# A change to a kernel

A Trainium2 kernel in Tile. Each change is traced through the code before it is run; then its result is given, and at the end why.

## The inputs

From the reference program:

~~~python
D_MODEL = 1024
BATCH = 1
SEQ = 1024
DEPTH = 1
PLE_DIM = 256
N_DIFF_HEADS = 8
DIFF_HEAD_DIM = 64
DIFF_V_DIM = 2 * DIFF_HEAD_DIM
N_RET_HEADS = 4
RET_KEY_DIM = 128
RET_VAL_DIM = 2 * RET_KEY_DIM
D_FF = 4 * D_MODEL
Q_BLOCK = 128
RET_CHUNK = 128
EPS = 1e-6
DIFF_QK_W = N_DIFF_HEADS * 2 * DIFF_HEAD_DIM
DIFF_V_W = N_DIFF_HEADS * DIFF_V_DIM
RET_QK_W = N_RET_HEADS * RET_KEY_DIM
RET_V_W = N_RET_HEADS * RET_VAL_DIM
IN_SPLITS = (DIFF_QK_W, DIFF_QK_W, DIFF_V_W,
             RET_QK_W, RET_QK_W, RET_V_W, RET_V_W,
             D_MODEL, D_MODEL)
D_IN = sum(IN_SPLITS)
kernel_name = "hybrid_diffattn_retention_gated_block"
_drawn_inputs = setup_inputs
def setup_inputs(seed: int = 0) -> dict:
    key = jax.random.key(seed)
    ks = jax.random.split(key, 24)
    f32 = jnp.float32
    nrm = lambda k, shape, s: (jax.random.normal(k, shape, f32) * s)
    gain = lambda k, shape: 1.0 + 0.02 * jax.random.normal(k, shape, f32)
    L = DEPTH
    return {
        "x": nrm(ks[0], (BATCH, SEQ, D_MODEL), 1.0),
        "p": nrm(ks[1], (DEPTH, BATCH, SEQ, PLE_DIM), 1.0),
        "g_mix": gain(ks[2], (L, D_MODEL)),
        "w_in": nrm(ks[3], (L, D_MODEL, D_IN), D_MODEL ** -0.5),
        "lam_q1": nrm(ks[4], (L, DIFF_HEAD_DIM), 0.1),
        "lam_k1": nrm(ks[5], (L, DIFF_HEAD_DIM), 0.1),
        "lam_q2": nrm(ks[6], (L, DIFF_HEAD_DIM), 0.1),
        "lam_k2": nrm(ks[7], (L, DIFF_HEAD_DIM), 0.1),
        "g_diff_sub": gain(ks[8], (L, DIFF_V_DIM)),
        "g_ret_sub": gain(ks[9], (L, N_RET_HEADS, RET_VAL_DIM)),
        "w_branch_diff": nrm(ks[10], (L, DIFF_V_W, D_MODEL), DIFF_V_W ** -0.5),
        "w_branch_ret": nrm(ks[11], (L, RET_V_W, D_MODEL), RET_V_W ** -0.5),
        "w_out": nrm(ks[12], (L, D_MODEL, D_MODEL), D_MODEL ** -0.5),
        "g_mlp": gain(ks[13], (L, D_MODEL)),
        "w_ff1": nrm(ks[14], (L, D_MODEL, D_FF), D_MODEL ** -0.5),
        "w_ff2": nrm(ks[15], (L, D_FF, D_MODEL), D_FF ** -0.5),
        "g_ple": gain(ks[16], (L, D_MODEL)),
        "w_ple_gate": nrm(ks[17], (L, D_MODEL, D_MODEL), D_MODEL ** -0.5),
        "w_ple": nrm(ks[18], (L, PLE_DIM, D_MODEL), PLE_DIM ** -0.5),
        "g_final": gain(ks[19], (D_MODEL,)),
    }
def setup_inputs(seed=0):
    import zlib
    import numpy as np
    out = dict(_drawn_inputs(seed))
    spreads = {}
    factors = {'g_mix': 2.93,
     'lam_k1': 4.391,
     'lam_q2': 4.605,
     'g_diff_sub': 178.721,
     'g_ret_sub': 75.953,
     'g_mlp': 10.022,
     'g_ple': 200.0,
     'g_final': 22.994,
     'p': 8.0,
     'w_ple_gate': 8.0,
     'w_ple': 8.0}
    for name, (base, spread) in spreads.items():
        noise = np.random.default_rng([zlib.crc32(name.encode()), seed]).standard_normal(out[name].shape)
        drawn = base * np.exp(spread * noise) if base else spread * noise
        out[name] = __import__('jax').numpy.asarray(drawn.astype(out[name].dtype))
    for name, factor in factors.items():
        out[name] = (out[name] * factor).astype(out[name].dtype)
    return out
~~~

## The kernel

This version passes the check below. Parts that the changes do not touch are left out, as marked.

~~~python
import math
from contextlib import ExitStack
import numpy as np
import concourse.bass as bass
import concourse.tile as tile
from concourse import mybir
from concourse._compat import with_exitstack
F32 = mybir.dt.float32
F32R = mybir.dt.float32r
AF = mybir.ActivationFunctionType
ALU = mybir.AluOpType
AX = mybir.AxisListType
PSUM = bass.MemoryType.PSUM
DRAM = bass.MemoryType.DRAM
P = 128
S = 1024
D = 1024
KT = D // P
ST = S // P
HALF = 512
HA = 8
HR = 4
DV = 256
DFF = 4096
DPLE = 256
EPS = 1e-6
LAM_INIT = 0.8 - 0.6 * math.exp(0.0)
C_QA, C_KA, C_VA, C_QR, C_KR, C_VR, C_GR, C_GA, C_GG = (
    0, 1024, 2048, 3072, 3584, 4096, 5120, 6144, 7168)
GAMMA = [1.0 - 2.0 ** (-5.0 - h) for h in range(HR)]
MASKED = -1e30
PLAN = ((2, 2, 2, 2, 2, 2, 1, 3),) * (HA - 1) + ((2, 2, 2, 2, 2, 2, 2, 8),)
LAST = 10
RET_FILL = (1, 4)
BANKS = {"mm": 2, "qk": 3, "sm": 2, "po": 1}
# ... lines 36 to 52 left out
def block_kernel(ctx: ExitStack, tc: tile.TileContext, t):
    nc = tc.nc
    count = [0]
    def uid(s):
        count[0] += 1
        return f"{s}_{count[0]}"
    big = ctx.enter_context(tc.tile_pool(name="big", bufs=1))
    small = ctx.enter_context(tc.tile_pool(name="small", bufs=1))
    pp = ctx.enter_context(tc.tile_pool(name="pp", bufs=2, space=PSUM))
    dram = ctx.enter_context(tc.tile_pool(name="dram", bufs=1, space=DRAM))
    def slot(tag, dt=F32, shape=(P, 2048), bufs=1):
        return big.tile(list(shape), dt, name=uid(tag), tag=tag, bufs=bufs)
    def bank(tag="mm"):
        return pp.tile([P, HALF], F32, name=uid(tag), tag=tag, bufs=BANKS[tag])
    def spill(name, *shape):
        return dram.tile([P, *shape], F32, name=name)
    def move(out, in_):
        nc.sync.dma_start(out=out.bitcast(F32), in_=in_.bitcast(F32))
# ... lines 71 to 80 left out
    x1_d = spill("x1_d", ST, D)
    u_d = spill("u_d", 7, DFF // 256, HALF)
    ident = small.tile([P, P], F32, name="ident")
    eps = small.tile([P, 1], F32, name="eps")
    mhalf = small.tile([P, 8], F32, name="mhalf")
    ones = small.tile([P, P], F32R, name="ones")
    gple = small.tile([P, KT], F32, name="gple")
    gret = small.tile([P, KT], F32, name="gret")
    gdif = small.tile([P, 1], F32, name="gdif")
    lam2 = small.tile([P, 4], F32, name="lam2")
    neglam = small.tile([P, 1], F32, name="neglam")
    def stat(n=1):
        return small.tile([P, 8], F32, name=uid("stat"), tag="stat", bufs=16)[:, 0:n]
    def split(src, hi, lo, scale=None):
        if scale is None:
            nc.scalar.copy(out=hi, in_=src)
            nc.vector.tensor_tensor(out=lo, in0=src, in1=hi.bitcast(F32), op=ALU.subtract)
        else:
            nc.scalar.activation(out=hi, in_=src, func=AF.Copy, scale=scale)
            nc.vector.scalar_tensor_tensor(
                out=lo, in0=src, scalar=scale, in1=hi.bitcast(F32), op0=ALU.mult, op1=ALU.subtract)
    def load_w(sources, tags=None):
        hi = slot(tags[0], F32R) if tags else slot("wh", F32R, bufs=2)
        lo = slot(tags[1], F32R) if tags else slot("wl", F32R, bufs=2)
        for i, src in enumerate(sources):
            raw = raw_tile()
            nc.sync.dma_start(out=raw.rearrange("p (a n) -> p a n", n=src.shape[-1]), in_=src)
            c = slice(i * 1024, (i + 1) * 1024)
            split(raw, hi[:, c], lo[:, c])
        return hi, lo
    def raw_tile():
        return slot("raw", F32, (P, 1024), bufs=3)
    def w_block(w, c0, n, k0, k1):
        return w[k0 * P:k1 * P, c0:c0 + n].rearrange("(kt p) n -> p kt n", p=P)
    def load_cols(w, c0):
        f = lambda a: a.rearrange("p (kt n) -> p kt n", n=256)
        hi, lo = load_w([w_block(w, c0, 256, 0, 4), w_block(w, c0, 256, 4, 8)])
        return f(hi), f(lo)
    def load_quad(w, quad, n0, tags=None):
        f = lambda a: a.rearrange("p (k n) -> p k n", k=4)
        hi, lo = load_w([w_block(w, n0, HALF, quad * 4 + k, quad * 4 + k + 2) for k in (0, 2)], tags)
        return f(hi), f(lo)
    def load_pair(w, r0, tags=None):
        f = lambda a: a.rearrange("p (k n) -> p k n", k=2)
        hi, lo = load_w([w_block(w, 0, D, r0 // P + k, r0 // P + k + 1) for k in (0, 1)], tags)
        return f(hi), f(lo)
    def act_tiles(tags, n=2):
        out = []
        it = iter(tags)
        for half in range(n):
            row = []
            for quad in range(2):
                hi = slot(next(it), F32R).rearrange("p (k s) -> p k s", k=4)
                lo = slot(next(it), F32R).rearrange("p (k s) -> p k s", k=4)
                row.append((hi, lo))
            out.append(row)
        return out
    def act_at(act, half, kt):
        hi, lo = act[half][kt // 4]
        return hi[:, kt % 4, :], lo[:, kt % 4, :]
    def t_steps(act, half, wh, wl, evac):
        ps = bank()
        for kt in range(KT):
            ah, al = act_at(act, half, kt)
            nc.tensor.matmul(out=ps, lhsT=wh(kt), rhs=ah, start=(kt == 0), stop=False)
            nc.tensor.matmul(out=ps, lhsT=wh(kt), rhs=al, start=False, stop=False)
            nc.tensor.matmul(out=ps, lhsT=wl(kt), rhs=ah, start=False, stop=(kt == KT - 1))
            if kt == KT - 1:
                evac(ps)
            if kt % 2:
                yield
    def n_steps(act, st, wh, wl, ps):
        half, o = st // 4, (st % 4) * P
        for kt in range(KT):
            ah, al = act_at(act, half, kt)
            ah, al = ah[:, o:o + P], al[:, o:o + P]
            nc.tensor.matmul(out=ps, lhsT=ah, rhs=wh(kt), start=(kt == 0), stop=False)
            nc.tensor.matmul(out=ps, lhsT=ah, rhs=wl(kt), start=False, stop=False)
            nc.tensor.matmul(out=ps, lhsT=al, rhs=wh(kt), start=False, stop=(kt == KT - 1))
            if kt % 4 == 3:
                yield
    def run(steps):
        for _ in steps:
            pass
    queue = []
    def fill(n):
        while n > 0 and queue:
            try:
                next(queue[0])
                n -= 1
            except StopIteration:
                queue.pop(0)
    def drain():
        fill(1 << 30)
    def rstd_of(ss, n):
        w = ss.shape[1]
        ms = stat(w)
        nc.vector.tensor_scalar(out=ms, in0=ss, scalar1=1.0 / n, scalar2=EPS, op0=ALU.mult, op1=ALU.add)
        r = stat(w)
        nc.gpsimd.tensor_tensor(out=r, in0=ms, in1=mhalf[:, 0:w], op=ALU.pow)
        return r
    def norm_rows(x, xn):
        ss = stat()
        nc.scalar.activation(out=xn, in_=x, func=AF.Square, accum_out=ss)
        r = rstd_of(ss, D)
        nc.vector.tensor_scalar(out=xn, in0=x, scalar1=r, scalar2=None, op0=ALU.mult)
    def norm_turn(xn, gcol, act, half, kts):
        for kt in kts:
            ps = bank("sm")
            for j in range(4):
                nc.tensor.transpose(out=ps[:, j * P:(j + 1) * P],
                                    in_=xn(half * 4 + j)[:, kt * P:(kt + 1) * P], identity=ident)
            hi, lo = act_at(act, half, kt)
            split(ps, hi, lo, scale=gcol[:, kt:kt + 1])
    def halves(tags):
        tiles = [slot(s).rearrange("p (a d) -> p a d", a=2) for s in tags]
        return lambda st: tiles[st // 2][:, st % 2, :]
    def hs(half):
        return slice(half * HALF, (half + 1) * HALF)
    def op_tiles(*tags):
        return [slot(s, F32R).rearrange("p (k s) -> p k s", k=4) for s in tags]
    def unit_prep(w, ca, cb, raw_tag, tt_tag, tags):
        raw = slot(raw_tag, bufs=2 if raw_tag[0] == "w" else 1)
        for n, c0 in enumerate((ca, cb)):
            nc.sync.dma_start(out=raw[:, n * 1024:(n + 1) * 1024].rearrange("p (k n) -> p k n", n=P),
                              in_=w_block(w, c0, P, 0, KT))
        b = raw.rearrange("p (b m) -> p b m", b=4)
        tt = slot(tt_tag).rearrange("p (b m) -> p b m", b=4)
        def pair(tag, src):
            g = slot(tag, F32R, bufs=2 if tag[0] == "w" else 1).rearrange("p (c m) -> p c m", c=2)
            split(src, g[:, 0, :], g[:, 1, :])
            g = g.rearrange("p c (o k n) -> p c o k n", o=2, n=P)
            return [(g[:, 0, o], g[:, 1, o]) for o in range(2)]
        def sub(out, x, y):
            nc.vector.tensor_tensor(out=out, in0=x, in1=y, op=ALU.subtract)
        ops = {}
        ops["b11"], ops["b21"] = pair(tags[0], raw[:, 0:1024])
        yield ops
        sub(tt[:, 1, :], b[:, 2, :], b[:, 0, :])
        sub(tt[:, 0, :], b[:, 3, :], tt[:, 1, :])
        ops["t2"], ops["t1"] = pair(tags[1], tt[:, 0:2, :].rearrange("p b m -> p (b m)"))
        yield ops
        sub(b[:, 2, :], b[:, 3, :], b[:, 2, :])
        ops["t3"], ops["b22"] = pair(tags[2], raw[:, 1024:2048])
        yield ops
        sub(tt[:, 2, :], b[:, 1, :], tt[:, 0, :])
        g = slot("raw", F32R, (P, 1024), bufs=3).rearrange("p (c m) -> p c m", c=2)
        split(tt[:, 2, :], g[:, 0, :], g[:, 1, :])
        g = g.rearrange("p c (k n) -> p c k n", n=P)
        ops["t4"] = g[:, 0], g[:, 1]
        yield ops
    def product(ps, w, a, first):
        for k in range(4):
            for n, (x, y) in enumerate(((w[0], a[0]), (w[0], a[1]), (w[1], a[0]))):
                nc.tensor.matmul(out=ps, lhsT=x[:, k, :], rhs=y[:, k, :], start=(first and k == 0 and n == 0),
                                 stop=(k == 3 and n == 2), skip_group_check=True)
    def product_n(ps, a, i, w, first):
        cs = slice(i * P, (i + 1) * P)
        for k in range(4):
            for n, (x, y) in enumerate(((a[0], w[0]), (a[0], w[1]), (a[1], w[0]))):
                nc.tensor.matmul(out=ps, lhsT=x[:, k, cs], rhs=y[:, k, :], start=(first and k == 0 and n == 0),
                                 stop=(k == 3 and n == 2), skip_group_check=True)
    def add(out, x, y, op=ALU.add, eng=None):
        (eng or nc.vector).tensor_tensor(out=out, in0=x, in1=y, op=op)
    def load_constants():
        nc.sync.dma_start(out=gple, in_=t["g_ple"][0].rearrange("(k p) -> p k", p=P))
        nc.sync.dma_start(out=gret, in_=t["g_ret_sub"][0].rearrange("h (e p) -> p (h e)", p=P))
        nc.sync.dma_start(out=gdif, in_=t["g_diff_sub"][0].rearrange("(k p) -> p k", p=P))
        nc.vector.tensor_scalar(out=gdif, in0=gdif, scalar1=1.0 - LAM_INIT, scalar2=None, op0=ALU.mult)
        onesf = raw_tile()
        lamt = onesf[:, HALF:HALF + 256].rearrange("p (a d) -> p a d", a=4)
        nc.vector.memset(onesf[:, 0:P], 1.0 / P)
# ... lines 253 to 255 left out
        for i in range(2):
            nc.vector.tensor_tensor(out=lamt[:, 2 * i, :], in0=lamt[:, 2 * i, :],
                                    in1=lamt[:, 2 * i + 1, :], op=ALU.mult)
            nc.vector.tensor_reduce(out=lam2[:, i:i + 1], in_=lamt[:, 2 * i, :], axis=AX.X, op=ALU.add)
        nc.scalar.activation(out=lam2[:, 2:4], in_=lam2[:, 0:2], func=AF.Exp)
        nc.vector.tensor_tensor(out=neglam, in0=lam2[:, 3:4], in1=lam2[:, 2:3], op=ALU.subtract)
        nc.vector.tensor_scalar(out=neglam, in0=neglam, scalar1=-LAM_INIT, scalar2=None, op0=ALU.add)
    x_d = t["x"][0]
    w_in = t["w_in"][0]
    T_TAGS = [f"T{i}" for i in range(8)]
# ... lines 266 to 270 left out
    def load_x0(st):
        xrow[st] = raw_tile()
        nc.sync.dma_start(out=xrow[st], in_=x_d[st * P:(st + 1) * P, :])
    def wide(tag):
        return slot(tag).rearrange("p (k n) -> p k n", k=4)
    def load_b(tag, c0, k0):
        b = wide(tag)
        for k in (0, 2):
            nc.sync.dma_start(out=b[:, k:k + 2, :], in_=w_block(w_in, c0, HALF, k0 + k, k0 + k + 2))
        return b
    def split_b(b):
        hi, lo = [slot(s, F32R, bufs=2).rearrange("p (k n) -> p k n", k=4) for s in ("wh", "wl")]
        for k in (0, 2):
            split(b[k // 2] if isinstance(b, list) else b[:, k:k + 2, :], hi[:, k:k + 2, :], lo[:, k:k + 2, :])
        return hi, lo
    load_x0(0)
    nc.sync.dma_start(out=gbc, in_=t["g_mix"].broadcast_to([P, D]))
    b11 = load_b("S0", C_VA, 0)
    load_x0(1)
    load_x0(2)
    b21 = load_b("S1", C_VA, 4)
    a11, a12 = op_tiles("T0", "T1"), op_tiles("T2", "T3")
    f11, f12 = wide("T4"), wide("T5")
    junk = slot("S3").rearrange("p (a d) -> p a d", a=2)
    def norm_row(st):
        x = xrow[st]
        ss = stat()
        nc.scalar.activation(out=junk[:, st % 2, :], in_=x, func=AF.Square, accum_out=ss)
        r = rstd_of(ss, D)
        nc.vector.scalar_tensor_tensor(out=x, in0=x, scalar=r, in1=gbc, op0=ALU.mult, op1=ALU.mult)
    def row_turned(st):
        x = xrow.pop(st)
        pt = []
        for quad in range(2):
            ps = bank("sm").rearrange("p (k s) -> p k s", s=P)
            for k in range(4):
                kt = quad * 4 + k
                nc.tensor.transpose(out=ps[:, k, :], in_=x[:, kt * P:(kt + 1) * P], identity=ident)
            pt.append(ps)
        if st + 3 < ST:
            load_x0(st + 3)
        return pt
    def first_half(st):
        cs = slice(st * P, (st + 1) * P)
        norm_row(st)
        for ps, f, (hi, lo) in zip(row_turned(st), (f11, f12), (a11, a12)):
            split(ps, hi[:, :, cs], lo[:, :, cs])
            nc.scalar.copy(out=f[:, :, cs], in_=ps)
    def second_half(st):
        cs = slice((st - 4) * P, (st - 3) * P)
        pt = row_turned(st)
        def small512(tag, bufs=1, dt=F32):
            return slot(tag, dt, (P, HALF), bufs=bufs).rearrange("p (k s) -> p k s", s=P)
        def put(f, op):
            split(f, op[0][:, :, cs], op[1][:, :, cs])
        f21, f1 = small512("o"), small512("sq")
        nc.scalar.copy(out=f21, in_=pt[0])
        add(f1, pt[1], f21)
        put(f1, s1)
        put(pt[1], a22)
        add(f1, f1, f11[:, :, cs], ALU.subtract)
        put(f1, s2o)
        add(f11[:, :, cs], f11[:, :, cs], f21, ALU.subtract, nc.gpsimd)
        add(f12[:, :, cs], f12[:, :, cs], f1, ALU.subtract, nc.gpsimd)
        hi, lo = small512("Ga", 2, F32R), small512("Ga", 2, F32R)
        split(f21, hi, lo)
        for i, d in enumerate((hi, lo)):
            move(a21_d[:, i, :, cs], d)
    def early_gate(g, raw_tag, tags):
        raw = slot(raw_tag)
        w = [slot(s, F32R).rearrange("p (kt n) -> p kt n", n=256) for s in tags]
        for i in range(2):
            c = slice(i * 1024, (i + 1) * 1024)
            nc.sync.dma_start(out=raw[:, c].rearrange("p (kt n) -> p kt n", n=256),
                              in_=w_block(w_in, C_GA + g * 256, 256, 4 * i, 4 * i + 4))
        yield
        for i in range(2):
            split(raw[:, i * 1024:(i + 1) * 1024].rearrange("p (kt n) -> p kt n", n=256),
                  *[a[:, 4 * i:4 * i + 4, :] for a in w])
        for u in range(2):
            yield from t_steps([[a11, a12]], 0, lambda kt: w[0][:, kt, u * P:(u + 1) * P],
                               lambda kt: w[1][:, kt, u * P:(u + 1) * P],
                               lambda ps: gate_out(2 * g + u, 0, AF.Sigmoid, ps))
    def gate_out(unit, half, func, ps):
        o = slot("Ga", F32, (P, HALF), bufs=2)
        nc.scalar.activation(out=o, in_=ps, func=func)
        nc.sync.dma_start(out=gt_d[:, unit, hs(half)], in_=o)
    def v_spill(d, st, c0, src, f=None):
        if f is None:
            g = slot(("s2", "Gb")[st % 2 if d is vr_d else 0], F32R, (P, 1024)).rearrange("p (a n) -> p a n", a=2)
            split(src, g[:, 0, :], g[:, 1, :])
            move(d[:, :, st, c0:c0 + HALF], g)
            return
        hi = slot(("o", "sq")[st % 2], F32R, (P, HALF))
        split(f, hi, f.bitcast(F32R))
        for i, g in enumerate((hi, f.bitcast(F32R))):
            move(d[:, i, st, c0:c0 + HALF], g)
    def v_first(ps, p1, i, w, d=None):
        if d is None:
            product_n(ps, a11, i, w, True)
            nc.scalar.copy(out=p1[:, i, :], in_=ps)
        else:
            product_n(ps, a12, i, w, False)
            v_spill(d, i, 0, ps)
    def v_prep(c0):
# ... lines 376 to 394 left out
        yield split_b(b21)
    def v_rest(d, p1, prep, after, ready=None):
        y = [slot(s, F32, (P, 1024)).rearrange("p (a n) -> p a n", a=2) for s in ("Gb", "s2")]
        p15 = lambda i: y[i // 2][:, i % 2, :]
# ... lines 399 to 410 left out
        def out(st, c0, ps, x):
            f = slot("Ga", F32, (P, HALF), bufs=2)
            add(f, ps, x)
            v_spill(d, st, c0, None, f)
# ... lines 415 to 437 left out
    pb = {}
    def va_first(i):
        pb[i] = bank(("qk", "qk", "qk", "po")[i])
        v_first(pb[i], p1a, i, w11)
# ... lines 442 to 455 left out
    a22, s1, s2o = op_tiles("T6", "T7"), op_tiles("S7", "S8"), op_tiles("S4", "S5")
# ... lines 457 to 460 left out
    for st in (5, 6, 7):
# ... lines 462 to 464 left out
    ps = [bank(("qk", "qk", "qk", "po")[i]) for i in range(4)]
# ... lines 466 to 483 left out
    s3, s4 = op_tiles("S6", "S9"), op_tiles("S10", "S11")
    ready = []
    for f, (hi, lo) in ((f12, s4), (f11, s3)):
# ... lines 487 to 491 left out
    def att_put(h):
        stage = [slot(s, F32R).rearrange("p (c s) -> p c s", c=2) for s in ("T4", "T5")]
        def put(n, half, src):
            g = stage[n][:, :, hs(half)]
            split(src, g[:, 0, :], g[:, 1, :], scale=None if n else 0.125)
            move(qk_d[:, h, n, :, hs(half)], g)
        return put
    def plain_put(d, func):
        def put(n, half, src):
            dst = src
            if (n, half) == (0, 1):
                dst = slot("Ga", F32, (P, HALF), bufs=2)
                nc.scalar.activation(out=dst, in_=src, func=func or AF.Copy)
            elif func:
                nc.scalar.activation(out=dst, in_=src, func=func)
            nc.sync.dma_start(out=d[:, n, hs(half)], in_=dst)
        return put
# ... lines 509 to 516 left out
    def in_prep(n):
        return unit_prep(w_in, *units[n][0:2], ("S1", "S0")[n % 2], "S2", ("wh", "wl", "wh"))
# ... lines 519 to 527 left out
        pa, pb, pc = bank(), bank("qk"), bank("qk")
        p1 = raw_tile()[:, 0:HALF]
# ... lines 530 to 553 left out
            a21 = op_tiles("T4", "T5")
# ... lines 555 to 557 left out
    def cols_steps(act, w, c0, evac, halves=(0, 1)):
        wh, wl = load_cols(w, c0)
        for half in halves:
            for u in range(2):
                yield from t_steps(act, half, lambda kt: wh[:, kt, u * P:(u + 1) * P],
                                   lambda kt: wl[:, kt, u * P:(u + 1) * P], lambda ps: evac(u, half, ps))
    def gate_steps(g, func, halves=(0, 1)):
        return cols_steps(hT, w_in, C_GA + g * 256, lambda u, half, ps: gate_out(2 * g + u, half, func, ps), halves)
    def bc4(a):
        return a[:, None, :].broadcast_to([P, 4, P])
# ... lines 568 to 585 left out
    def ret_kn(tmp):
        kn = slot("S3", F32R).rearrange("p (a c k) -> p a c k", a=2, k=P)
        for half in range(2):
            pt = bank("sm").rearrange("p (c k) -> p c k", k=P)
            for j in range(4):
                c = half * 4 + j
                nc.tensor.transpose(out=pt[:, j, :], in_=tmp[:, 1, c * P:(c + 1) * P], identity=ident)
            split(pt, kn[:, 0, half * 4:half * 4 + 4, :], kn[:, 1, half * 4:half * 4 + 4, :])
        return kn
    def ret_v(h):
        v = [slot(s, F32R).rearrange("p (c e) -> p c e", e=DV) for s in (("S4", "S5"), ("S10", "S11"))[h % 2]]
        for i in range(2):
            move(v[i], vr_d[:, i, :, h * DV:(h + 1) * DV])
        return v
    def ret_sg(h):
        sg = slot(("S2", "S6")[h % 2]).rearrange("p (e s) -> p e s", e=2)
        nc.sync.dma_start(out=sg, in_=sg_d[:, 2 * h:2 * h + 2, :])
        return sg
    PASSES = ((0, 0), (0, 1), (1, 0))
# ... lines 605 to 623 left out
        ss = stat(8)
        def update(c):
            up = bank("sm")[:, 0:DV]
            for i, (x, y) in enumerate(PASSES):
                nc.tensor.matmul(out=up, lhsT=kn[:, x, c, :], rhs=v[y][:, c, :], start=(i == 0), stop=(i == 2))
            new = rfs[:, c % 2, :]
            if c == 0:
                nc.vector.tensor_copy(out=new, in_=up)
            else:
                nc.vector.scalar_tensor_tensor(out=new, in0=rfs[:, (c - 1) % 2, :], scalar=gc, in1=up,
                                               op0=ALU.mult, op1=ALU.add)
            split(new, rsp[:, 0, c % 2, :], rsp[:, 1, c % 2, :])
# ... lines 636 to 669 left out
    def att_load(h):
        qs, kh, kl = [slot(s, F32R).rearrange("p (c s) -> p c s", c=2)
                      for s in (("S1", "S2", "S4"), ("S9", "S10", "S11"))[h % 2]]
        for c in range(2):
            for d in range(2):
                move(qs[B64[d], c, :], qk_d[B64[c], h, 0, int(c != d), :])
                move(kh[B64[d], c, :], qk_d[B64[c], h, 1, 0, :])
                move(kl[B64[d], c, :], qk_d[B64[c], h, 1, 1, :])
        v = slot(("S5", "S0")[h % 2], F32R).rearrange("p (a c e) -> p a c e", a=2, e=P)
        for i in range(2):
            move(v[:, i], va_d[:, i, :, h * P:(h + 1) * P])
        qkh[h], vhl[h] = (qs, kh, kl), (v[:, 0], v[:, 1])
# ... lines 682 to 714 left out
        p0, p1 = pr[:, 0, 0:w], pr[:, 1, 0:w]
# ... lines 716 to 718 left out
    def turn(b):
        i, g = b % ST, b // 2
        if b % 2 == 0:
            turned[g] = [slot(s, F32R).rearrange("p (k q) -> p k q", q=256) for s in ("S7", "S8")]
        ath, atl = turned[g]
        q = slice(b % 2 * P, b % 2 * P + P)
        for k0 in range(0, i + 1, 4):
            n = min(4, i + 1 - k0)
            tp = bank("sm").rearrange("p (k q) -> p k q", q=P)[:, 0:n, :]
            for k in range(n):
                nc.tensor.transpose(out=tp[:, k, :], in_=probs[b][:, (k0 + k) * P:(k0 + k + 1) * P], identity=ident)
            split(tp, ath[:, k0:k0 + n, q], atl[:, k0:k0 + n, q])
# ... lines 731 to 743 left out
    def squares(j):
        o = slot("o", F32, (P, HALF))
        sq = slot("sq", F32, (P, HALF))
        nc.scalar.copy(out=o, in_=po[j])
        nc.scalar.activation(out=sq, in_=po[j], func=AF.Square)
        s2 = slot("s2", F32R, (P, 1024)).rearrange("p (a q) -> p a q", a=2)
        split(sq, s2[:, 0, :], s2[:, 1, :])
        return j, o, sq, s2
    def finish(j, o, rt, s2):
        pm = bank("sm")
        nc.tensor.matmul(out=pm, lhsT=ones, rhs=s2[:, 0, :], start=True, stop=False)
        nc.tensor.matmul(out=pm, lhsT=ones, rhs=s2[:, 1, :], start=False, stop=True)
        nc.scalar.activation(out=rt, in_=pm, func=AF.Sqrt, bias=eps)
        for k in range(4):
            nc.vector.reciprocal(out=rt[:, k * P:(k + 1) * P], in_=rt[:, k * P:(k + 1) * P])
        nc.vector.scalar_tensor_tensor(out=o, in0=o, scalar=gdif, in1=rt, op0=ALU.mult, op1=ALU.mult)
        if j // 2 == HA - 1:
            split(o, *act_at(ya, j % 2, j // 2))
        else:
            nc.sync.dma_start(out=ya_d[:, j // 2, hs(j % 2)], in_=o)
    def att_tile(b, n):
        if b + 1 < HA * ST:
            m = int(n > 1 and (b + 1) % ST > 3)
            scores(b + 1, m)
            n -= m
        late = None
        if b % 2 == 0 and b:
            weigh(b // 2 - 1)
            if b % 4 == 0:
                late = squares(b // 4 - 1)
        fill(n)
        if b < HA * ST:
            turn(b)
        if late:
            finish(*late)
    for g in (4, 5, 6, 7):
        queue.append(gate_steps(g, AF.Sigmoid, (1,) if g < 6 else (0, 1)))
    gates = iter((0, 1, 2, 3))
    qk = ret_qk(0)
    tmp = next(qk)
    v = ret_v(0)
    qd, kd = next(qk)
    for h in range(HR):
        if h == 0:
            fill(2)
        kn = ret_kn(tmp)
        if h + 1 < HR:
            qk = ret_qk(h + 1)
            tmp = next(qk)
        sg = ret_sg(h)
        sT, rfs = ret_scores(h, qd, kd)
        if h + 1 < HR:
            v1 = ret_v(h + 1)
        else:
            att_load(0)
        yn = ret_chain(h, qd, kn, v, sT, rfs)
        if h + 1 < HR:
            qd, kd = next(qk)
            v = v1
        fill(RET_FILL[1])
        ret_turn(h, yn, sg)
    drain()
    def reload(src, act, half):
        for k in range(0, KT, 2):
            n = min(2, KT - 1 - k)
            raw = raw_tile().rearrange("p (k s) -> p k s", k=2)[:, 0:n, :]
            nc.sync.dma_start(out=raw, in_=src[:, k:k + n, hs(half)])
            split(raw, *[a[:, k % 4:k % 4 + n, :] for a in act[half][k // 4]])
    def branch_steps(act, w, g, finish, load):
        def evac(u, half, ps):
            nt = 2 * g + u
            finish(nt, half, ps, *load(nt, half))
        return cols_steps(act, w, g * 256, evac)
    def load_r(nt, half):
        sg = slot("Ga", F32, (P, HALF), bufs=2)
        nc.sync.dma_start(out=sg, in_=gt_d[:, 8 + nt, hs(half)])
        return sg,
    def fin_r(nt, half, ps, sg):
        nc.vector.tensor_tensor(out=sg, in0=ps, in1=sg, op=ALU.mult)
        nc.sync.dma_start(out=mr_d[:, nt, hs(half)], in_=sg)
    yr = []
    def reload_yr(half):
        yr.extend(act_tiles(T_TAGS[4 * half:4 * half + 4], 1))
        for quad in range(2):
            for i in range(2):
                move(yr[half][quad][i], yr_d[:, i, quad * 4:quad * 4 + 4, hs(half)])
    def last_gate(g):
        for n, _ in enumerate(gate_steps(g, AF.Copy)):
            yield
            if n % 8 == 7:
                reload_yr(n // 8)
    ya, mixed = [], []
    early = []
    def load_early():
        for tag, src in (("T4", gt_d), ("T5", mr_d)):
            early.append(wide(tag))
            nc.sync.dma_start(out=early[-1], in_=src[:, 0:4, hs(0)])
        nc.scalar.activation(out=early[0], in_=early[0], func=AF.Sigmoid)
    def load_a(nt, half):
        if nt < 4 and half == 0:
            return early[0][:, nt, :], early[1][:, nt, :]
        sg = slot("Ga", F32, (P, HALF), bufs=2)
        m = slot(("o", "sq")[half], F32, (P, HALF))
        nc.sync.dma_start(out=m, in_=mr_d[:, nt, hs(half)])
        nc.sync.dma_start(out=sg, in_=gt_d[:, nt, hs(half)])
        nc.scalar.activation(out=sg, in_=sg, func=AF.Sigmoid)
        return sg, m
    def fin_a(nt, half, ps, sg, m):
        nc.vector.tensor_tensor(out=sg, in0=ps, in1=sg, op=ALU.mult)
        nc.vector.tensor_tensor(out=sg, in0=sg, in1=m, op=ALU.add)
        split(sg, *act_at(mixed, half, nt))
    held = {}
    def diff_half(g, half):
# ... lines 857 to 859 left out
            mixed.extend(act_tiles(T_TAGS[0:4], 1))
            load_early()
        if (g, half) == (0, 1):
            mixed.extend(act_tiles(T_TAGS[4:8], 1))
        wh, wl = held[g]
        for u in range(2):
            def evac(ps):
                fin_a(2 * g + u, half, ps, *load_a(2 * g + u, half))
            yield from t_steps(ya, half, lambda kt: wh[:, kt, u * P:(u + 1) * P],
                               lambda kt: wl[:, kt, u * P:(u + 1) * P], evac)
    gates = list(gates)
    for g in gates[:-1]:
        queue.append(gate_steps(g, AF.Copy))
    queue.append(last_gate(gates[-1]))
    for g in range(4):
        queue.append(branch_steps(yr, t["w_branch_ret"][0], g, fin_r, load_r))
    scores(0)
    for h in range(HA):
        for i in range(ST):
            if i == 2 and h + 1 < HA:
                att_load(h + 1)
            if (h, i) == (HA - 1, 3):
                ya.extend(act_tiles(["S4", "S5", "S1", "S2"], 1))
                reload(ya_d, ya, 0)
                held[0] = load_cols(t["w_branch_diff"][0], 0)
                for g in range(2):
                    queue.append(diff_half(g, 0))
            if (h, i) == (HA - 1, 7):
                ya.extend(act_tiles(["S9", "S10", "S11", "S3"], 1))
            att_tile(h * ST + i, PLAN[h][i])
    att_tile(HA * ST, LAST)
    reload(ya_d, ya, 1)
    drain()
    wq = [None, None]
    for g, half in ((0, 1), (1, 1), (2, 0), (2, 1), (3, 0), (3, 1)):
        run(diff_half(g, half))
        if (g, half) == (1, 1):
            wq[1] = [load_quad(t["w_out"][0], quad, HALF, ("S0", "S6", "S7", "S8")[2 * quad:2 * quad + 2])
                     for quad in range(2)]
    wq[0] = [load_quad(t["w_out"][0], quad, 0) for quad in range(2)]
    gain = slot("s2", F32, (P, 1024))
    nc.sync.dma_start(out=gain, in_=t["g_mlp"].broadcast_to([P, D]))
    a11, a12 = op_tiles("S4", "S5"), op_tiles("S1", "S2")
    f11, f12 = wide("S9"), wide("S10")
    rows, xns = {}, {}
    def row_half(st, n):
        if st not in rows:
            rows[st] = raw_tile()
            nc.sync.dma_start(out=rows[st], in_=x_d[st * P:(st + 1) * P, :])
        ps = bank("qk")
        run(n_steps(mixed, st, lambda kt: wq[n][kt // 4][0][:, kt % 4, :],
                    lambda kt: wq[n][kt // 4][1][:, kt % 4, :], ps))
        add(rows[st][:, hs(n)], ps, rows[st][:, hs(n)])
    def row_norm(st):
        row = rows.pop(st)
        nc.sync.dma_start(out=x1_d[:, st, :], in_=row)
        xns[st] = slot("Gb", F32, (P, 1024))
        ss = stat()
        nc.scalar.activation(out=xns[st], in_=row, func=AF.Square, accum_out=ss)
        r = rstd_of(ss, D)
        nc.vector.scalar_tensor_tensor(out=xns[st], in0=row, scalar=r, in1=gain, op0=ALU.mult, op1=ALU.mult)
    def row_turn(st):
        cs = slice((st % 4) * P, (st % 4 + 1) * P)
        pt = []
        for quad in range(2):
            q = bank("sm").rearrange("p (k s) -> p k s", s=P)
            for k in range(4):
                kt = quad * 4 + k
                nc.tensor.transpose(out=q[:, k, :], in_=xns[st][:, kt * P:(kt + 1) * P], identity=ident)
            pt.append(q)
        if st < 4:
            for q, f, (hi, lo) in zip(pt, (f11, f12), (a11, a12)):
                nc.scalar.copy(out=f[:, :, cs], in_=q)
                split(q, hi[:, :, cs], lo[:, :, cs])
            return
        def small512(tag):
            return slot(tag, F32, (P, HALF)).rearrange("p (k s) -> p k s", s=P)
        def put(f, op):
            split(f, op[0][:, :, cs], op[1][:, :, cs])
        f21, f1 = small512("o"), small512("sq")
        nc.scalar.copy(out=f21, in_=pt[0])
        add(f1, pt[1], f21)
        put(f1, s1)
        add(f1, f1, f11[:, :, cs], ALU.subtract)
        put(f1, s2o)
        put(pt[1], a22)
        add(f11[:, :, cs], f11[:, :, cs], f21, ALU.subtract, nc.gpsimd)
        add(f12[:, :, cs], f12[:, :, cs], f1, ALU.subtract, nc.gpsimd)
    row_half(0, 1)
    row_half(0, 0)
    for st in range(4):
        row_norm(st)
        row_half(st + 1, 0)
        row_turn(st)
        if st < 3:
            row_half(st + 1, 1)
    a22, s1, s2o = op_tiles("T0", "T1"), op_tiles("T2", "T3"), op_tiles("S11", "S3")
    row_half(5, 0)
    row_half(6, 0)
    row_half(4, 1)
    row_norm(4)
    row_half(7, 0)
    row_turn(4)
    row_half(5, 1)
    row_norm(5)
    UNITS = DFF // 256
    w1, w2 = t["w_ff1"][0], t["w_ff2"][0]
    preps, opsof, begun = {}, {}, {}
    def prep_step(u):
        if u >= UNITS:
            return
        if u not in preps:
            preps[u] = unit_prep(w1, u * P, DFF // 2 + u * P, "wl", "T4", ("wh", "T5", "T6"))
        opsof[u] = next(preps[u])
    def unit_begin(u):
        ops = opsof[u]
        ux = slot(("T7", "S9")[u % 2]).rearrange("p (i s) -> p i s", i=4)
        pa, pb = bank(), bank("qk")
        p1 = slot("Ga", F32, (P, HALF), bufs=2)
        product(pa, ops["b11"], a11, True)
        nc.scalar.copy(out=p1, in_=pa)
        product(pb, ops["b21"], a12, True)
        add(ux[:, 2, :], pb, p1)
        relu2(ux[:, 2, :])
        begun[u] = pa, ux
    def relu2(c):
        nc.vector.scalar_tensor_tensor(out=c, in0=c, scalar=0.0, in1=c, op0=ALU.max, op1=ALU.mult)
    prep_step(0)
    row_half(6, 1)
    row_turn(5)
    row_norm(6)
    prep_step(1)
    row_half(7, 1)
    row_turn(6)
    row_norm(7)
    unit_begin(0)
    row_turn(7)
    s3, s4 = op_tiles("S0", "S6"), op_tiles("S7", "S8")
    for f, (hi, lo) in ((f11, s3), (f12, s4)):
        prep_step(0)
        for k in (0, 2):
            split(f[:, k:k + 2, :], hi[:, k:k + 2, :], lo[:, k:k + 2, :])
    prep_step(0)
    unit_begin(1)
    for u in range(UNITS):
        if u not in begun:
            unit_begin(u)
        now, (pa, ux) = opsof.pop(u), begun.pop(u)
        uy = slot("S10").rearrange("p (i s) -> p i s", i=4)
        pc = bank("qk")
        u2 = slot(("o", "sq")[u % 2], F32, (P, HALF))
        p5 = slot(("s2", "Gb")[u % 2], F32, (P, 1024))[:, 0:HALF]
        if u:
            prep_step(u + 1)
        product(pa, now["t2"], s2o, False)
        nc.scalar.copy(out=u2, in_=pa)
        product(pc, now["t1"], s1, True)
        nc.scalar.copy(out=p5, in_=pc)
        prep_step(u + 1)
        product(pa, now["t3"], s3, False)
        add(ux[:, 3, :], pa, p5)
        relu2(ux[:, 3, :])
        add(ux[:, 0, :], ux[:, 2, :], ux[:, 3, :])
        product(pc, now["b22"], s4, False)
        add(uy[:, 2, :], pc, u2)
        relu2(uy[:, 2, :])
        add(uy[:, 0, :], ux[:, 2, :], uy[:, 2, :])
        add(uy[:, 2, :], uy[:, 2, :], ux[:, 3, :], ALU.subtract)
        prep_step(u + 1)
        product(pa, now["t4"], a22, False)
        nc.scalar.activation(out=uy[:, 1, :], in_=pa, func=AF.Relu)
        nc.scalar.activation(out=uy[:, 1, :], in_=uy[:, 1, :], func=AF.Square)
        add(ux[:, 1, :], ux[:, 3, :], uy[:, 1, :])
        nc.sync.dma_start(out=u_d[:, 0:4, u, :], in_=ux)
        add(uy[:, 1, :], uy[:, 1, :], ux[:, 2, :], ALU.subtract)
        nc.sync.dma_start(out=u_d[:, 4:7, u, :], in_=uy[:, 0:3, :])
        prep_step(u + 1)
    xs = halves(("S0", "S6", "S7", "S8"))
    hilo = iter((("S4", "S5", "S1", "S2"), ("wh", "wl", "wh", "wl"), ("T0", "T1", "T2", "T3")) * 8)
    raws = iter((("T7", "T4"), ("S11", "S3"), ("T5", "T6"), ("S9", "S10")) * 6)
    SIDE = ("S4", "S5", "S10", "S11")
    def w2_load(out, block, g):
        r0 = (block // 2) * (DFF // 2) + g * 256
        nc.sync.dma_start(out=out.rearrange("p (k n) -> p k n", k=2),
                          in_=w_block(w2, (block % 2) * HALF, HALF, r0 // P, r0 // P + 2))
    B11, B12, B21, B22 = range(4)
    PAIRS = (
        ((2, 4), (B12, B22), ((0, 0, 1, ALU.subtract),), (((1, 1), (3, 1)), ((0, -1), (1, 1)))),
        ((0, 1), (B22, B11), ((0, 1, 0, ALU.add),), (((0, 1), (3, 1)), ((2, 1), (3, -1)))),
        ((3, 6), (B21, B22, B11), ((1, 0, 1, ALU.add), (0, 0, 2, ALU.subtract)),
         (((0, 1), (2, 1)), ((0, 1),))),
    )
    def w2_bank(i):
        return bank(("mm", "mm", "qk", "qk", "qk", "sm", "sm", "po")[i])
    def quarter(q, i):
        return xs((q // 2) * 4 + i)[:, (q % 2) * HALF:(q % 2 + 1) * HALF]
    def put_quarters(ps, goals, i):
        for q, sign in goals:
            x = quarter(q, i)
            nc.vector.tensor_tensor(out=x, in0=x, in1=ps, op=ALU.add if sign > 0 else ALU.subtract)
    def w2_products(banks, a, b, g):
        for i, ps in enumerate(banks):
            m, st = i // 4, i % 4
            for k in range(2):
                for n, (x, y) in enumerate(((0, 0), (0, 1), (1, 0))):
                    nc.tensor.matmul(out=ps, lhsT=a[x][:, m, k, st * P:(st + 1) * P], rhs=b[y][:, m, k, :],
                                     start=(g == 0 and k == 0 and n == 0), stop=(g == 7 and k == 1 and n == 2))
    v4 = lambda a: a.rearrange("p (m k n) -> p m k n", k=2, n=HALF)
    for us, blocks, sums, goals in PAIRS:
        banks = [w2_bank(i) for i in range(8)]
        for g in range(8):
# ... lines 1071 to 1078 left out
            for r, blk in zip(rbs, blocks):
                w2_load(r, blk, g)
            for dst, x, y, op in sums:
                nc.vector.tensor_tensor(out=rbs[dst], in0=rbs[x], in1=rbs[y], op=op)
            tags = next(hilo)
            hl = [slot(s, F32R, bufs=2 if s[0] == "w" else 1) for s in tags]
            split(ra, hl[0], hl[1])
            split(rb, hl[2], hl[3])
# ... lines 1087 to 1094 left out
    def xn(st):
        if st // 2 not in xnt:
            xnt[st // 2] = slot(SIDE[st // 2]).rearrange("p (a d) -> p a d", a=2)
        return xnt[st // 2][:, st % 2, :]
    banks = [w2_bank(i) for i in (2, 3, 4, 7)]
    for g in range(8):
# ... lines 1101 to 1105 left out
        nc.vector.tensor_tensor(out=rb[:, 0:1024], in0=rb[:, 0:1024], in1=rb[:, 1024:2048], op=ALU.add)
        ha, hb = [slot(s, F32R).rearrange("p (c m) -> p c m", c=2) for s in (("T4", "T5"), ("T6", "T7"))[g % 2]]
        split(ra, ha[:, 0, :], ha[:, 1, :])
        split(rb[:, 0:1024], hb[:, 0, :], hb[:, 1, :])
# ... lines 1110 to 1113 left out
        if g == 1:
            pT = [slot(s, F32R).rearrange("p (k s) -> p k s", k=2) for s in ("S9", "S2")]
            p_d = t["p"][0, 0].rearrange("(c p) e -> p c e", p=P)
            for half in range(2):
                pn = raw_tile().rearrange("p (c e) -> p c e", e=DPLE)
                nc.sync.dma_start(out=pn, in_=p_d[:, half * 4:half * 4 + 4, :])
                for k in range(2):
                    pt = bank("sm")
                    for j in range(4):
                        nc.tensor.transpose(out=pt[:, j * P:(j + 1) * P],
                                            in_=pn[:, j, k * P:(k + 1) * P], identity=ident)
                    split(pt, pT[0][:, k, hs(half)], pT[1][:, k, hs(half)])
            wph, wpl = load_pair(t["w_ple"][0], 0, ("S3", "S1"))
        if 2 <= g < 6:
# ... lines 1128 to 1131 left out
    for st in range(4, ST):
        norm_rows(xs(st), xn(st))
    gfin = slot("Gb", F32, (P, D))
    nc.sync.dma_start(out=gfin, in_=t["g_final"].unsqueeze(0).broadcast_to([P, D]))
    ss_a = stat(8)
    for n0 in (0, HALF):
        wq = [load_quad(t["w_ple_gate"][0], quad, n0, SIDE[2 * quad:2 * quad + 2] if n0 else None) for quad in range(2)]
        for st in range(ST):
            ss_ = slice(st * P, (st + 1) * P)
            pe = bank("qk")
            mm = [(a[:, k, ss_], w[:, k, n0:n0 + HALF]) for k in range(2)
                  for a, w in ((pT[0], wph), (pT[0], wpl), (pT[1], wph))]
            for i, (l, r) in enumerate(mm):
                nc.tensor.matmul(out=pe, lhsT=l, rhs=r, start=(i == 0), stop=(i == len(mm) - 1))
            ps = bank()
            run(n_steps(h3T, st, lambda kt: wq[kt // 4][0][:, kt % 4, :], lambda kt: wq[kt // 4][1][:, kt % 4, :], ps))
            if n0 == 0 and st < 2:
                norm_turn(xn, gple, h3T, 1, range(st * 4, st * 4 + 4))
            sg = slot("Ga", F32, (P, HALF), bufs=2)
            nc.scalar.activation(out=sg, in_=ps, func=AF.Sigmoid)
            nc.vector.tensor_tensor(out=sg, in0=pe, in1=sg, op=ALU.mult)
            xa = xs(st)[:, n0:n0 + HALF]
            nc.vector.tensor_tensor(out=xa, in0=sg, in1=xa, op=ALU.add)
            ss = ss_a[:, st:st + 1] if n0 == 0 else stat()
            nc.scalar.activation(out=sg, in_=xa, func=AF.Square, accum_out=ss)
            nc.vector.tensor_tensor(out=xa, in0=xa, in1=gfin[:, n0:n0 + HALF], op=ALU.mult)
            if n0 == 0:
                nc.vector.tensor_scalar(out=ss, in0=ss, scalar1=1.0 / D, scalar2=EPS, op0=ALU.mult, op1=ALU.add)
                continue
            nc.vector.scalar_tensor_tensor(out=ss, in0=ss, scalar=1.0 / D, in1=ss_a[:, st:st + 1],
                                           op0=ALU.mult, op1=ALU.add)
            r = stat()
# ... lines 1164 to 1169 left out
_INS = ["x", "p", "g_mix", "w_in", "lam_q1", "lam_k1", "lam_q2", "lam_k2", "g_diff_sub", "g_ret_sub",
        "w_branch_diff", "w_branch_ret", "w_out", "g_mlp", "w_ff1", "w_ff2", "g_ple", "w_ple_gate",
        "w_ple", "g_final"]
def kernel(**inputs):
# ... lines 1174 to 1179 left out
    for name, a in given.items():
        arrays[f"in_{name}"] = a
        t[name] = nc.dram_tensor(f"in_{name}", a.shape, mybir.dt.from_np(a.dtype), kind="ExternalInput").ap()
    t["out"] = nc.dram_tensor("out_0", (1, S, D), F32, kind="ExternalOutput").ap()
# ... lines 1184 to 1188 left out
~~~

## The check

Each version is built for the chip and then run in the instruction-level simulator with its race detector on. The run must end, and the outputs must be finite and agree with the reference within bounds. A version can fail by a data race, a semaphore race, a deadlock, NaN or inf, wrong values, a read of memory that it has not written, or a refusal by the build. The simulator fills memory that was never written with NaN and refuses most reads of bytes that still belong to an earlier tile. Tile gives a tile its slot at its first write; tiles of one tag take their slots in the order in which the code first writes them, while other ready work may be reordered; a deadlock over slots is found when the kernel is built.

## Change 1, to the kernel above

~~~diff
--- before.py
+++ after.py
@@ -199,11 +199,14 @@
         return slice(half * HALF, (half + 1) * HALF)
     def op_tiles(*tags):
         return [slot(s, F32R).rearrange("p (k s) -> p k s", k=4) for s in tags]
-    def unit_prep(w, ca, cb, raw_tag, tt_tag, tags):
+    def unit_raw(w, ca, cb, raw_tag):
         raw = slot(raw_tag, bufs=2 if raw_tag[0] == "w" else 1)
         for n, c0 in enumerate((ca, cb)):
             nc.sync.dma_start(out=raw[:, n * 1024:(n + 1) * 1024].rearrange("p (k n) -> p k n", n=P),
                               in_=w_block(w, c0, P, 0, KT))
+        return raw
+    def unit_prep(w, ca, cb, raw_tag, tt_tag, tags, raw=None):
+        raw = raw or unit_raw(w, ca, cb, raw_tag)
         b = raw.rearrange("p (b m) -> p b m", b=4)
         tt = slot(tt_tag).rearrange("p (b m) -> p b m", b=4)
         def pair(tag, src):
@@ -902,23 +905,36 @@
     a11, a12 = op_tiles("S4", "S5"), op_tiles("S1", "S2")
     f11, f12 = wide("S9"), wide("S10")
     rows, xns = {}, {}
-    def row_half(st, n):
+    held_ps = {}
+    def row_product(st, n):
         if st not in rows:
             rows[st] = raw_tile()
             nc.sync.dma_start(out=rows[st], in_=x_d[st * P:(st + 1) * P, :])
-        ps = bank("qk")
+        held_ps[st, n] = bank("qk")
         run(n_steps(mixed, st, lambda kt: wq[n][kt // 4][0][:, kt % 4, :],
-                    lambda kt: wq[n][kt // 4][1][:, kt % 4, :], ps))
-        add(rows[st][:, hs(n)], ps, rows[st][:, hs(n)])
-    def row_norm(st):
-        row = rows.pop(st)
+                    lambda kt: wq[n][kt // 4][1][:, kt % 4, :], held_ps[st, n]))
+    def row_add(st, n):
+        add(rows[st][:, hs(n)], held_ps.pop((st, n)), rows[st][:, hs(n)])
+    def row_half(st, n):
+        row_product(st, n)
+        row_add(st, n)
+    sums = {}
+    def row_square(st):
+        row = rows[st]
         nc.sync.dma_start(out=x1_d[:, st, :], in_=row)
         xns[st] = slot("Gb", F32, (P, 1024))
-        ss = stat()
-        nc.scalar.activation(out=xns[st], in_=row, func=AF.Square, accum_out=ss)
-        r = rstd_of(ss, D)
-        nc.vector.scalar_tensor_tensor(out=xns[st], in0=row, scalar=r, in1=gain, op0=ALU.mult, op1=ALU.mult)
-    def row_turn(st):
+        sums[st] = stat()
+        nc.scalar.activation(out=xns[st], in_=row, func=AF.Square, accum_out=sums[st])
+    def row_rstd(st):
+        sums[st] = rstd_of(sums[st], D)
+    def row_scale(st):
+        nc.vector.scalar_tensor_tensor(out=xns[st], in0=rows.pop(st), scalar=sums.pop(st), in1=gain,
+                                       op0=ALU.mult, op1=ALU.mult)
+    def row_norm(st):
+        row_square(st)
+        row_rstd(st)
+        row_scale(st)
+    def row_turn(st, late=None):
         cs = slice((st % 4) * P, (st % 4 + 1) * P)
         pt = []
         for quad in range(2):
@@ -938,13 +954,17 @@
             split(f, op[0][:, :, cs], op[1][:, :, cs])
         f21, f1 = small512("o"), small512("sq")
         nc.scalar.copy(out=f21, in_=pt[0])
+        if late:
+            late()
         add(f1, pt[1], f21)
         put(f1, s1)
         add(f1, f1, f11[:, :, cs], ALU.subtract)
         put(f1, s2o)
         put(pt[1], a22)
-        add(f11[:, :, cs], f11[:, :, cs], f21, ALU.subtract, nc.gpsimd)
-        add(f12[:, :, cs], f12[:, :, cs], f1, ALU.subtract, nc.gpsimd)
+        def rest():
+            add(f11[:, :, cs], f11[:, :, cs], f21, ALU.subtract)
+            add(f12[:, :, cs], f12[:, :, cs], f1, ALU.subtract)
+        return rest
     row_half(0, 1)
     row_half(0, 0)
     for st in range(4):
@@ -954,24 +974,16 @@
         if st < 3:
             row_half(st + 1, 1)
     a22, s1, s2o = op_tiles("T0", "T1"), op_tiles("T2", "T3"), op_tiles("S11", "S3")
-    row_half(5, 0)
-    row_half(6, 0)
-    row_half(4, 1)
-    row_norm(4)
-    row_half(7, 0)
-    row_turn(4)
-    row_half(5, 1)
-    row_norm(5)
     UNITS = DFF // 256
     w1, w2 = t["w_ff1"][0], t["w_ff2"][0]
-    preps, opsof, begun = {}, {}, {}
+    preps, opsof, begun, raws_of = {}, {}, {}, {}
     def prep_step(u):
         if u >= UNITS:
             return
         if u not in preps:
-            preps[u] = unit_prep(w1, u * P, DFF // 2 + u * P, "wl", "T4", ("wh", "T5", "T6"))
+            preps[u] = unit_prep(w1, u * P, DFF // 2 + u * P, "wl", "T4", ("wh", "T5", "T6"), raws_of.get(u))
         opsof[u] = next(preps[u])
-    def unit_begin(u):
+    def unit_begin(u, later=False):
         ops = opsof[u]
         ux = slot(("T7", "S9")[u % 2]).rearrange("p (i s) -> p i s", i=4)
         pa, pb = bank(), bank("qk")
@@ -979,28 +991,44 @@
         product(pa, ops["b11"], a11, True)
         nc.scalar.copy(out=p1, in_=pa)
         product(pb, ops["b21"], a12, True)
-        add(ux[:, 2, :], pb, p1)
-        relu2(ux[:, 2, :])
         begun[u] = pa, ux
+        def rest():
+            add(ux[:, 2, :], pb, p1)
+            relu2(ux[:, 2, :])
+        return rest if later else rest()
     def relu2(c):
         nc.vector.scalar_tensor_tensor(out=c, in0=c, scalar=0.0, in1=c, op0=ALU.max, op1=ALU.mult)
+    order = tc.manual_schedule()
+    order.__enter__()
+    row_half(5, 0)
+    row_half(6, 0)
+    row_half(4, 1)
+    row_norm(4)
+    row_product(7, 0)
+    for u in range(2):
+        raws_of[u] = unit_raw(w1, u * P, DFF // 2 + u * P, "wl")
+    row_turn(4)()
+    row_product(5, 1)
+    row_add(7, 0)
+    row_add(5, 1)
+    row_norm(5)
+    row_product(6, 1)
+    row_turn(5, lambda: (row_add(6, 1), row_square(6)))()
+    row_rstd(6)
     prep_step(0)
-    row_half(6, 1)
-    row_turn(5)
-    row_norm(6)
+    row_scale(6)
+    row_product(7, 1)
+    rest6 = row_turn(6, lambda: (row_add(7, 1), row_square(7)))
+    row_rstd(7)
     prep_step(1)
-    row_half(7, 1)
-    row_turn(6)
-    row_norm(7)
-    unit_begin(0)
-    row_turn(7)
-    s3, s4 = op_tiles("S0", "S6"), op_tiles("S7", "S8")
-    for f, (hi, lo) in ((f11, s3), (f12, s4)):
-        prep_step(0)
-        for k in (0, 2):
-            split(f[:, k:k + 2, :], hi[:, k:k + 2, :], lo[:, k:k + 2, :])
+    row_scale(7)
+    sum0 = unit_begin(0, True)
+    rest6()
+    rest7 = row_turn(7, sum0)
     prep_step(0)
-    unit_begin(1)
+    sum1 = unit_begin(1, True)
+    rest7()
+    sum1()
     for u in range(UNITS):
         if u not in begun:
             unit_begin(u)
@@ -1015,6 +1043,13 @@
         nc.scalar.copy(out=u2, in_=pa)
         product(pc, now["t1"], s1, True)
         nc.scalar.copy(out=p5, in_=pc)
+        if u == 0:
+            s3, s4 = op_tiles("S0", "S6"), op_tiles("S7", "S8")
+            for f, (hi, lo) in ((f11, s3), (f12, s4)):
+                prep_step(0)
+                for k in (0, 2):
+                    split(f[:, k:k + 2, :], hi[:, k:k + 2, :], lo[:, k:k + 2, :])
+            order.__exit__(None, None, None)
         prep_step(u + 1)
         product(pa, now["t3"], s3, False)
         add(ux[:, 3, :], pa, p5)
~~~

### Trace

1. Hunks in order.
 - `unit_prep` splits into `unit_raw` (tag "wl", two DMAs) plus an optional `raw`.
 - `row_half` splits into `row_product` and `row_add`, with the "qk" bank held in `held_ps`.
 - `row_norm` splits into `row_square`, `row_rstd` and `row_scale` ("Gb", stats).
 - `row_turn` gains `late`, and returns `rest`, which updates f11 (S9) and f12 (S10) on the vector engine instead of GpSimd.
 - `raws_of` feeds `unit_prep`. `unit_begin(u, later)` can postpone its `ux` sum (T7 or S9).
 - A `tc.manual_schedule()` region opens before row 5. The row and unit steps inside it are reordered.
 - The s3/s4 splits (S0, S6, S7, S8) move from before the unit loop into trip u == 0, after the `p5` copy, where the region closes.

2. Is the early "wl" load safe? `wq[0]` holds both "wl" and both "wh" slots, and its last reader is `row_product(7, 0)`. `raws_of[0]` and `raws_of[1]` are loaded directly after that, so two tiles take two slots. `prep_step(0)` and `prep_step(1)` then write one "wh" each, also after it. For u >= 2, `raws_of.get(u)` is None and `unit_raw` runs inside the generator. `raw or unit_raw(...)` relies on a tile being truthy, which the printed lines do not decide. The order of writes and last reads closes the slot question.

3. Do the three "qk" banks suffice? Rows (5,0), (6,0) and (4,1) each take one and release it at their add. (7,0) takes the first again and keeps it through `row_turn(4)`; (5,1) takes the second; `row_add(7, 0)` and `row_add(5, 1)` free both. (6,1) is freed in the `late` of turn 5, (7,1) in the `late` of turn 6. `pb` of unit 0 is freed by `sum0` inside turn 7, and `pb` of unit 1 by `sum1`. At most two are held, below `"qk": 3`.

4. Is a row buffer short? "raw" has 3 slots: rows 4, 5 and 6 fill them. Row 7's load needs row 4's slot, whose last read is `row_scale(4)` inside `row_norm(4)`, written before `row_product(7, 0)`. Closed by that order.

5. Does "Gb" (one slot) block? `row_square(6)` writes `xns[6]` from the `late` of turn 5. The transposes reading `xns[5]` stand in the quad loop above `late()`. The same holds for 7 against 6. `sums[st]` is written by `accum_out`, replaced in `row_rstd`, and popped in `row_scale`; each write precedes its read.

6. Are f21 and f1 ("o", "sq", one slot each) still intact when `rest` reads them? `rest6()` is called before `row_turn(7, sum0)` makes new ones, and `rest7()` before `u2` takes "o" in trip 0. `s2o` is built with the old f11 before `rest` changes it, and f1 then holds f21 + f22 - f11, the value f12 must lose. The moved adds read two SBUF operands at partition 0, legal on the vector engine. The arithmetic stands.

7. Are prep steps counted right? Unit 0: one before `row_scale(6)`, one after turn 7, two in the u == 0 block, which makes four. "t2" and "t1" come from step two, before `product(pa, now["t2"], ...)`. `now` is the same dict that steps three and four fill, so "t3", "b22" and "t4" arrive. Unit 1: one before the loop, three in trip 0, again four. Unit 1's step two rewrites T4 and T5 after unit 0's step four and after the t1 product. No fault.

8. T7 for `ux` of unit 0: its first write is `add(ux[:, 2, :], pb, p1)` in `sum0`. T7 earlier held `mixed` for rows 4 to 7, last read by `row_product(7, 1)`, which is earlier. Free in time.

9. S9 for `ux` of unit 1: `ux = slot(("T7", "S9")[u % 2])` gives "S9" with bufs=1. S9 holds f11, from `f11, f12 = wide("S9"), wide("S10")`. When does f11 end? Its last readers are `rest7()` and, later, `split(f[:, k:k + 2, :], hi..., lo...)` for (f11, s3). Before the change these splits ran ahead of `unit_begin(1)`. Now the written order is `sum1 = unit_begin(1, True)`, `rest7()`, `sum1()`, then the loop, and only in trip u == 0, after the p5 copy, the split of f11.

10. Postponing helps only down to `sum1()`, which performs the first write of unit 1's `ux`, at `add(ux[:, 2, :], pb, p1)`. That write needs the single S9 slot, and f11 gives it up only after its last accessor, the s3 split. The split's second half is a vector `nc.vector.tensor_tensor(out=lo, ...)`, behind `sum1()` on the same vector engine.

11. Could other ready work move ahead? Both `sum1()` and the splits lie between `order.__enter__()` and `order.__exit__(None, None, None)`. The call's name says that the written order is kept there. Then the vector add waits for f11's release, f11's release waits for the split's vector subtract, and that subtract waits behind the add. The Trainium skill says the VectorE queue is strict FIFO (PSUM page), so the engine itself cannot let the subtract pass. Only a scheduler free to reorder would escape the cycle, since the split depends on nothing from `sum1`.

12. Does S10 have the same problem? `uy = slot("S10")` is named before the f12 split, but its first write is `add(uy[:, 2, :], pc, u2)` after b22, behind the split. Slots come at first write, so S10 is free by then. S0, S6, S7 and S8 were read last by `row_product(7, 1)`, before s3 and s4 are written. The p5 copy in "s2" follows the last read of `gain` in `row_scale(7)`.

13. Weighing: banks, raw slots, Gb, values and prep counts all hold. The one fault is S9: within a region of fixed order, unit 1's `ux` is written before the last read of f11, on one slot, with the releasing instruction behind it on the same engine. The slot allocator should meet this cycle while the kernel is built, ahead of any wrong value. The remaining doubt is how strictly `manual_schedule` fixes the order. The forecast is a deadlock over the S9 slot.

Verdict before the run: it deadlocks (chance of passing: 9 in 100).

### Result

The version deadlocked.

~~~text
DeadlockException: Deadlock detected!
Tile wl_1704_10449 (needed by I-10450, InstDMACopy from kernel.py::205) is waiting for a slot of tag 'wl' of pool 'big' (bufs=2); all of that tag's slots are held by wl_1641_10053, wl_1642_10056.
Tile S3_1919_12420 (needed by I-12423, InstDMACopy from kernel.py::1078) is waiting for a slot of tag 'S3' of pool 'big' (bufs=1); all of that tag's slots are held by S3_1629_9932.
Tile T4_1672_10235 (needed by I-10383, InstTensorTensor from kernel.py::218) is waiting for a slot of tag 'T4' of pool 'big' (bufs=1); all of that tag's slots are held by T4_1661_10175.
Tile S9_1683_10299 (needed by I-10330, InstTensorTensor from kernel.py::247) is waiting for a slot of tag 'S9' of pool 'big' (bufs=1); all of that tag's slots are held by S9_1584_9581.
If the tiles on a line above must be live at the same time, raise bufs= for their tag or give some of them another tag.
  line 1219, in kernel: with tile.TileContext(nc) as tc:
~~~

## Trying a fix

Steps 9 to 11 found it. `S9_1683_10299` is unit 1's `ux`, wanted by I-10330, the add in `sum1()`; its holder `S9_1584_9581` is `f11`. The T4, wl and S3 lines wait downstream. The repair must put `sum1()` behind the `f11` splits.

~~~diff
--- before.py
+++ after.py
@@ -1029,5 +1029,4 @@
     sum1 = unit_begin(1, True)
     rest7()
-    sum1()
     for u in range(UNITS):
         if u not in begun:
@@ -1050,4 +1049,5 @@
                 for k in (0, 2):
                     split(f[:, k:k + 2, :], hi[:, k:k + 2, :], lo[:, k:k + 2, :])
+            sum1()
             order.__exit__(None, None, None)
         prep_step(u + 1)
~~~

The first write of unit 1's `ux` now stands behind both splits of `f11`, so S9 is released first. Postponing it keeps `pb` of unit 1 live beside `pc` of unit 0: two of three "qk" banks. Both "mm" banks and both "Ga" slots suffice until then. T4 passes on after unit 0's step four. What remains is a second cycle that this one hid inside the fixed order, which the recount of T5, T6, raw and wl does not show. Chance of passing: 86 in 100.

The patched version passed the check.

The run confirms that the S9 cycle was the only thing that stopped the build, and that no second one lay behind it; the patched version was not run on a chip. The patch cures the fault for the check. It gives up unit 1's early sum, and adds slightly more order than needed: `sum1()` could stand directly after the `f11` splits, ahead of those of `f12`.

## Why change 1 failed

Tile gives a slot at the first write and frees it after the last access, so on a tag with one slot the next tile's first write must be able to run after every access to the tile before it. A fixed order that puts that write first can never be met. In the kernel before the change, the splits of `f11` stood ahead of `unit_begin(1)`, so S9 was free when `ux` was written.

On a chip. The build stops while the instructions are being ordered, so no program exists and nothing reaches a chip.

The trace in hindsight. Steps 9 to 11 decided it, and they hold. The result settles step 11's doubt, which rested on the call's name: the order within `manual_schedule` was not relaxed enough to escape.

It also bears on step 2's open point. The message shows both "wl" slots held by wl_1641 and wl_1642, the two consecutive early loads, so `raw or unit_raw(...)` likely used those tiles and made no new ones; the patched version keeps that line and passes. Step 12's clearance of S10 is borne out by the patched version, which leaves the order of the `f12` split and the first write of `uy` as it was and passes.

To carry over. When a change moves a tile's last accesses later, or a later tile's first write earlier, inside a fixed-order region, check for each tag that a slot is free at every first write: fewer than `bufs` earlier tiles of the tag may still have accesses to come. With one slot, postponing the write helps only if it passes the last access to the tile before it.
